# A change to a kernel

A Trainium2 kernel in raw Bass. Each change is traced through the code before it is run; then its result is given, and at the end why.

## The inputs

From the reference program:

~~~python
D_MODEL = 1024
BATCH = 1
SEQ = 128
DEPTH = 2
DEC_BATCH = 1
DEC_SEQ = 512
PAST_LEN = 128
GRID_W = 64
CHUNK = 128
EPS = 1e-6
GMLP_GROUPS = 4
GMLP_W = 256
CONV_W = 256
CONV_K = 31
RET_HEADS = 4
RET_DK = 64
RET_DV = 64
RET_W = RET_HEADS * RET_DV
MLA_HEADS = 4
MLA_Q_LORA = 192
MLA_KV_LORA = 128
MLA_NOPE = 64
MLA_ROPE = 32
MLA_V = 64
MLA_W = MLA_HEADS * MLA_V
MIX_W = GMLP_W + CONV_W + RET_W + MLA_W
ROPE_THETA = 10000.0
N_EXPERTS = 16
EXPERT_FF = 1024
EC_CAPACITY = 2
IN_SIZES = (GMLP_W, GMLP_W, CONV_W, CONV_W, RET_HEADS * RET_DK, RET_HEADS * RET_DK, RET_W, RET_W, RET_W, MLA_Q_LORA, MLA_KV_LORA, MLA_ROPE)
IN_W = sum(IN_SIZES)
F32 = jnp.float32
kernel_name = 'hybrid_prefix_diffusion_trunk'
~~~

The reference program's inputs, by name, type and shape:

~~~text
x_prompt: float32 [1, 128, 1024]
x_sample: float32 [1, 512, 1024]
cache_mla_ckv: float32 [1, 2, 128, 128]
cache_mla_kpe: float32 [1, 2, 128, 32]
state_ret: float32 [1, 2, 2, 4, 64, 64]
c: float32 [1, 1024]
c_ctx: float32 [1024]
w_mod: float32 [2, 1024, 6144]
b_mod: float32 [2, 6144]
norm1_g: float32 [2, 1024]
w_in: float32 [2, 1024, 2656]
sg_norm_g: float32 [2, 256]
sg_w: float32 [2, 4, 128, 128]
sg_b: float32 [2, 4, 128]
conv_w: float32 [2, 31, 256]
conv_b: float32 [2, 256]
conv_ln_g: float32 [2, 256]
conv_ln_b: float32 [2, 256]
conv_pw: float32 [2, 256, 256]
ret_decay_f: float32 [2, 4]
ret_decay_b: float32 [2, 4]
ret_gn_g: float32 [2, 256]
q_norm_g: float32 [2, 192]
w_uq: float32 [2, 192, 384]
kv_norm_g: float32 [2, 128]
w_ukv: float32 [2, 128, 512]
w_out: float32 [2, 1024, 1024]
norm2_g: float32 [2, 1024]
router: float32 [2, 1024, 16]
w_gate: float32 [2, 16, 1024, 1024]
w_up: float32 [2, 16, 1024, 1024]
w_down: float32 [2, 16, 1024, 1024]
final_norm_g: float32 [1024]
~~~

## The kernel

This version passes the check below. Parts that the changes do not touch are left out, as marked.

~~~python
from contextlib import ExitStack
import concourse.bass as bass
from concourse import mybir
import numpy as np
F32 = mybir.dt.float32
U32 = mybir.dt.uint32
ALU = mybir.AluOpType
ACT = mybir.ActivationFunctionType
AX = mybir.AxisListType
P = 128
D = 1024
KD = D // P
DEPTH = 2
TS, TP = 4, 1
NT = TS + TP
CTX = TS
# ... lines 17 to 21 left out
NG = GW // P
# ... lines 23 to 27 left out
QL, KL, ROPE, NOPE, QK = 192, 128, 32, 64, 96
MLA_IN = QL + KL + ROPE
EXPERTS, FF = 16, 1024
# ... lines 31 to 34 left out
STRIP = 32
SLOTS = CAPS + STRIP
GROWS = CAPS + CAPP
# ... lines 38 to 76 left out
PARTS = 4
HELD = (0, 1, 2, 5)
HELD_UNITS = [PARTS * g + i for g in HELD for i in range(PARTS - 1)]
# ... lines 80 to 86 left out
def mod_job(u):
    if u // PARTS not in HELD:
        return f"mod.{u}"
    return f"group.{u // PARTS}" if u % PARTS == PARTS - 1 else None
TOKEN_MAJOR = ("vg", "rv", "rgf", "rgb")
W_JOBS, T_JOBS, N_JOBS = [], [], []
for _s in STEPS:
    _k, _, _a = _s.partition(":")
    if _k == "mod":
        for _w, _i in mod_steps(*map(int, _a.split("-"))):
            N_JOBS += [f"modc.{_i}"] if _w == "cols" else [mod_job(_i)] if mod_job(_i) else []
    elif _k == "modc":
        N_JOBS += [f"modc.{_a}"]
    elif _k == "norm1":
        W_JOBS += [f"{_k}.w{i}" for i in range(2)]
        T_JOBS += [f"{_k}.{i}" for i in range(4, KD + 2)]
    elif _k == "in":
        W_JOBS += ["mla_a.s", "mla_a.p", "mla_b"] if _a == "mla" else [f"{_a}.s", f"{_a}.p"] if _a in TOKEN_MAJOR else [f"{_a}.0", f"{_a}.1"]
        T_JOBS += ["ktok.0", "ktok.1", "ktok.p"] if _a == "rk" else []
    elif _k == "latents":
        T_JOBS += ["cq.0", "cq.1", "cq.p", "ckv.0", "ckv.1", "kpe.0", "kpe.1"]
    elif _k == "mla_q":
        W_JOBS += ["q.0", "q.1", "q.2"]
        T_JOBS += [f"qh.{h}" for h in range(HEADS)] + ["qh.p"]
# ... lines 111 to 116 left out
    elif _k == "conv_var":
        N_JOBS += ["var"]
# ... lines 119 to 124 left out
        W_JOBS += ["g1.s", "g1.p"]
    elif _k == "retention":
        N_JOBS += [f"kv.{t}" for t in range(NT)]
        N_JOBS += [f"rs.{_t}.{_h}" for _t in range(NT) for _h in range(2)]
        T_JOBS += [f"ro.{_t}.{_h}" for _t in range(NT) for _h in range(2)]
        T_JOBS += ["yc.0", "yc.1", "yc.p"]
    elif _k == "out":
# ... lines 132 to 138 stand in the diff
        T_JOBS += ["afft.s"]
    elif _k == "tables":
        T_JOBS += ["tables"]
    elif _k == "rows_g2":
        W_JOBS += ["g2.s", "g2.p"]
    if _k in ("att", "att_end"):
        for _i in [int(_a)] if _k == "att" else range(NBLOCK, ATT_STEPS):
            if weighed_at(_i) is not None:
                N_JOBS += [f"pv.{weighed_at(_i)}"]
            if turned_at(_i) is not None:
                T_JOBS += [f"pt.{turned_at(_i)}"] + ([f"pt.{turned_at(_i)}b"] if turned_at(_i) < NBLOCK - 1 else [])
for _jobs in (W_JOBS, T_JOBS, N_JOBS):
    if len(_jobs) % 2:
        _jobs.append("spare")
OUT_TILES = (CTX, *range(TS))
# ... lines 154 to 156 left out
T_EXPERT = 2
POOL_TILES = 3
COMBINED = EXPERTS * T_EXPERT
T_MOE = COMBINED + COMBINE
LAST = EXPERTS - 1
# ... lines 162 to 172 stand in the diff
        out[name] = (at, at + n)
        at += n
    return out, at
PAT, NPARAM = spans(PARAMS)
NGAIN = PAT["bmod"][1]
CAT, NCONST = spans(CONSTS)
NSMALL = 432
KEPT = PAT["router"][1]
START = 1
class Jobs:
    def __init__(self, jobs, moe, per_expert, done, out, ahead=0):
        self.at = {j: i for i, j in enumerate(jobs)}
        self.dense, self.layer, self.expert, self.done_sem, self.out_sem = len(jobs), len(jobs) + moe, per_expert, done, out
        self.ahead = ahead
        assert len(self.at) == len(jobs) and self.layer % 2 == 0 and per_expert % 2 == 0 and ahead % 2 == 0
    def index(self, job):
        return self.at[job] if isinstance(job, str) else self.dense + job
    def buf(self, job):
        return self.index(job) % 2
    def full(self, l, job, e=0):
        return l * self.layer + e * self.expert + self.index(job) + self.ahead
    def half(self, l, job, e=0):
        return l * (self.layer // 2) + e * (self.expert // 2) + self.index(job) // 2 + self.ahead // 2
    def claim(self, pe, l, job, e=0):
        pe.wait_ge(self.out_sem[self.buf(job)], START + self.half(l, job, e))
    def finish(self, ins):
        ins.then_inc(self.done_sem, 1)
    def wait(self, eng, l, job, e=0):
        eng.wait_ge(self.done_sem, START + self.full(l, job, e) + 1)
    def take(self, ins, job):
        ins.then_inc(self.out_sem[self.buf(job)], 1)
    def taken(self, eng, l, job, e=0):
        eng.wait_ge(self.out_sem[self.buf(job)], START + self.half(l, job, e) + 1)
# ... lines 206 to 217 left out
    def start_layer(self, l, before=0):
# ... lines 219 to 223 left out
    def wait(self, n):
        self.eng.wait_ge(self.sem, self.base + n)
# ... lines 226 to 231 left out
def build(nc, io):
    ctx = ExitStack()
    with ctx:
# ... lines 235 to 238 left out
        def carve(region, at, *dims, parts=(0, P)):
            n = int(np.prod(dims))
            v = region[parts[0]:parts[1], at:at + n]
            names = " ".join(f"d{i}" for i in range(len(dims)))
            return v.rearrange(f"p ({names}) -> p {names}", **{f"d{i}": d for i, d in enumerate(dims)}) if len(dims) > 1 else v
# ... lines 244 to 251 left out
        RING = 12
        ring_r = sb("ring", RING * 2 * D)
# ... lines 254 to 256 left out
        def par(name, *dims, parts=(0, P)):
            return carve(par_r, PAT[name][0], *(dims or (PARAMS[name],)), parts=parts)
        def con(name, *dims, parts=(0, P)):
            return carve(con_r, CAT[name][0], *(dims or (CONSTS[name],)), parts=parts)
# ... lines 261 to 268 left out
        A2 = carve(sb("scale2", KD * 2), 0, KD, 2)
# ... lines 270 to 290 left out
        def room(n):
            r_at[0] += n
            assert r_at[0] <= RING * 2 * D
            return r_at[0] - n
        MLA0 = room(max(NT * MLA_IN, 3 * NTOK))
        mla = carve(ring_r, MLA0, NT, MLA_IN)
        prob = carve(ring_r, MLA0, 3, NTOK)
        LAT0 = room(HEADS * NTOK + HEADS * NKEY + 6 * GW + NKEY)
        qhT = carve(ring_r, LAT0, HEADS, NTOK, parts=(0, QK))
        khT = carve(ring_r, LAT0 + HEADS * NTOK, HEADS, NKEY)
        vall = carve(ring_r, LAT0 + HEADS * (NTOK + NKEY), 6, GW)
        ckvT = carve(ring_r, LAT0 + HEADS * (NTOK + NKEY) + 6 * GW, NKEY)
        kdk = carve(ring_r, LAT0, 2, NT, GW)
        otok = carve(ring_r, LAT0 + 2 * NT * GW, NT, 2 * GW)
        osq = carve(ring_r, LAT0 + 4 * NT * GW, NT, 2 * GW)
        QT0 = room(NG * NTOK)
        cqT = carve(ring_r, QT0, NG, NTOK)
        qT = carve(ring_r, QT0, NG, NTOK)
        UV0 = room(2 * NG * NTOK)
        uT = carve(ring_r, UV0, NG, NTOK)
        vg = carve(ring_r, UV0 + NG * NTOK, NT, GW)
        probT = carve(ring_r, UV0, 4, NTOK)
        sm = carve(ring_r, UV0, 2, 2, 2 * GW)
        GL0 = room(NG * CROW)
        glu = carve(ring_r, GL0, NG, CROW)
        csq = carve(ring_r, GL0, NG, NTOK)
        CA0 = room(NG * CVAL)
        cacc = carve(ring_r, CA0, NG, CVAL)
        zT = carve(ring_r, CA0, NG, NTOK)
        kvs = carve(ring_r, CA0, NT, 2, NG * NOPE)
        lat_sq = carve(ring_r, UV0, NT, QL + KL)
        rot_k = carve(ring_r, UV0 + NT * (QL + KL), TS, ROPE)
        rot_q = carve(ring_r, UV0, TS, HEADS, ROPE)
        CS0 = room(NG * NTOK)
        cscr = carve(ring_r, CS0, NG, NTOK)
        qdec = carve(ring_r, CS0, 2, NG, P)
        yct = carve(ring_r, CS0, NT, GW)
        KT0 = room(2 * NG * NTOK)
        kT = carve(ring_r, KT0, NG, NTOK)
        ktok = carve(ring_r, KT0 + NG * NTOK, NT, GW)
        qtok = carve(ring_r, KT0, NT, HEADS * QK)
        RV0 = room(3 * NT * GW)
        rv = carve(ring_r, RV0, NT, GW)
        gates = carve(ring_r, RV0 + NT * GW, 2, NT, GW)
        g1b = carve(h_r, 0, 2, D)
        qTd = carve(h_r, 2 * D, 2, NG, SAMPLE)
        otmp = carve(h_r, 2 * D, 2, HALFW)
        sret = carve(h_r, 2 * D + 2 * NG * SAMPLE, TS, 2, NG, NOPE)
# ... lines 339 to 346 stand in the diff
        def moe(*dims, parts=(0, P)):
            at = moe_at[0]
            moe_at[0] += int(np.prod(dims))
            assert moe_at[0] <= KD * NTOK
            return carve(h_r, at, *dims, parts=parts)
# ... lines 352 to 365 left out
        rows = xn_r[0:GROWS, 0:D]
        last_places, last_con = moe(2), moe(PROMPT)
        token_no = xn_r[:, CTX * D:CTX * D + SAMPLE]
        last_lat = xn_r[:, CTX * D + SAMPLE:CTX * D + 2 * SAMPLE]
        rows_h = nc.dram_tensor("moe_rows", (NTOK, D), F32, kind="Internal").ap()
        sums_h = nc.dram_tensor("moe_sums", (NTOK + DUMMY, D), F32, kind="Internal").ap()
# ... lines 372 to 375 left out
        T = Jobs(T_JOBS, T_MOE, T_EXPERT, sem("turned_done"), [sem("turned_out0"), sem("turned_out1")])
        N = Jobs(N_JOBS, 0, 0, sem("narrow_done"), [sem("narrow_out0"), sem("narrow_out1")])
# ... lines 378 to 404 left out
        s_out_half, s_out3, s_routed, s_tile_lg = sem("out_half_done"), sem("out3_landed"), sem("router_scaled"), sem("tile_logits_done")
# ... lines 406 to 417 left out
        def bank(R, job, rows=P):
            return {id(W): psW, id(T): psT, id(N): psN}[id(R)][0:rows, R.buf(job), :]
# ... lines 420 to 439 left out
        def _(sp):
# ... lines 441 to 497 left out
            def layer(l, more):
# ... lines 499 to 515 left out
                N.wait(sp, l, "lg.s")
# ... lines 517 to 555 left out
            sp.dma_start(stream_r[:, 0:D], io["final_g"].partition_broadcast(P)).then_inc(s_fg, 16)
# ... lines 557 to 562 left out
        def _(pe):
            mm = nc.tensor.matmul
# ... lines 565 to 655 left out
            def latents(l):
# ... lines 657 to 663 left out
                rows = [ctxt[:, t, :] for t in range(TS)] + [cache, ctxt[:, CTX, :]]
# ... lines 665 to 830 left out
            def retention(l):
# ... lines 832 to 834 left out
                for t in range(NT):
# ... lines 836 to 838 left out
                    for d in dirs:
                        for c in range(NG):
                            for half in range(2):
                                h = 2 * c + half
                                at = (d * NG + c) * 64
# ... lines 844 to 854 left out
                def ret_cross(t):
# ... lines 856 to 858 left out
                    for half in range(2):
                        T.claim(pe, l, f"ro.{t}.{half}")
                    if t == CTX:
                        return
                    for d in range(2):
                        for c in range(NG):
                            for half in range(2):
                                p = slice(half * 64, half * 64 + 64)
                                first = t == (0 if d == 0 else TS - 1)
                                st = par("s0", 2, NG, NOPE)[p, d, c, :] if first else sret[p, t, d, c, :]
                                mm(bank(T, f"ro.{t}.{half}")[:, (d * NG + c) * 64:(d * NG + c + 1) * 64], qTd[p, d, c, t * P:(t + 1) * P], st,
                                   start=(d == 0 and c == 0), stop=False)
                def ret_inner(t):
                    for half in range(2):
                        N.taken(pe, l, f"rs.{t}.{half}")
                    for half in range(2):
                        for d in range(2):
                            for c in range(NG):
                                h = 2 * c + half
                                ins = mm(bank(T, f"ro.{t}.{half}")[:, (d * NG + c) * 64:(d * NG + c + 1) * 64], sm[:, t % 2, d, half * GW + c * P:half * GW + (c + 1) * P],
                                         rv[:, t, h * 64:(h + 1) * 64], start=(t == CTX and d == 0 and c == 0), stop=(d == 1 and c == NG - 1))
                        T.finish(ins)
# ... lines 881 to 888 left out
                for t in range(NT):
                    if t < NSTREAM:
                        if t == 0:
                            W.claim(pe, l, f"o.{CTX}")
# ... lines 893 to 897 left out
                W.claim(pe, l, "o.0")
# ... lines 899 to 906 left out
            def out_part(l, t, u, chunks):
                for k in chunks:
                    ins = mm(bank(W, f"o.{t}")[:, u * GW:(u + 1) * GW], yT[:, k, t * P:(t + 1) * P], out_weights[u][:, k, :],
                             start=(u % 2 == 0 and k == OTHERS[0]), stop=(u % 2 == 1 and k == RET_CHUNKS[-1]))
                return ins
            def out_turn(l, i, half):
                t = OUT_TILES[i]
                pe.wait_ge(s_res, 2 * (l * NT + i) + half + 1)
                o = bank(T, f"xt.{t}.{half}")
                transposes(l, f"xt.{t}.{half}", [(o[:, j * P:(j + 1) * P], x[:, t, (4 * half + j) * P:(4 * half + j + 1) * P]) for j in range(4)])
            def tile_logits(l, i):
                t = OUT_TILES[i]
# ... lines 919 to 932 stand in the diff
                    ins.then_inc(s_tile_lg, 1)
            def out_proj(l):
                for j in ("yc.1", "yc.p"):
                    T.taken(pe, l, j)
                for i, t in enumerate(OUT_TILES):
                    chunks = RET_CHUNKS if i < 2 else ALL
                    if i >= 2:
# ... lines 940 to 945 stand in the diff
                    out_part(l, t, 2, chunks)
                    if i == 0:
                        pe.wait_ge(s_out3, 16 * l + 16)
                    if i == NT - 1:
                        out_turn(l, i, 0)
                    W.finish(out_part(l, t, 3, ALL))
                    if i:
                        tile_logits(l, i - 1)
# ... lines 954 to 962 stand in the diff
                    ins = mm(bank(N, "bias.r", 2)[:, 0:EXPERTS], modT[:, 3 * KD + k, :], rt[:, k, 0:EXPERTS], start=(k == 0), stop=(k == KD - 1))
                N.finish(ins)
                N.taken(pe, l, "bias.r")
                N.claim(pe, l, "bias")
                for s_ in range(2):
                    ins = mm(bank(N, "bias")[:, s_ * EXPERTS:(s_ + 1) * EXPERTS], ident[0:2, s_:s_ + 1].broadcast_to([2, P]), bias_rows[0:2, :], start=True, stop=True)
                N.finish(ins)
            def choose(l, which):
                pe.wait_ge(s_aff, 2 * l + (2 if which == "s" else 1))
                o = bank(T, f"afft.{which}", EXPERTS)
                tiles = range(TS) if which == "s" else [CTX]
                transposes(l, f"afft.{which}", [(o[:, n * P:(n + 1) * P], aff[:, t, :]) for n, t in enumerate(tiles)])
            def turn_tables(l):
                pe.wait_ge(s_chosen, l + 1)
                T.claim(pe, l, "tables")
# ... lines 978 to 983 left out
                T.finish(ins)
            def rows_g2(l):
                N.taken(pe, l, "modc.5")
                W.claim(pe, l, "g2.s")
                o = bank(W, "g2.s")
                for k in range(KD):
                    ins = nc.tensor.transpose(o[:, k * P:(k + 1) * P], modT[:, 5 * KD + k, 1:2].broadcast_to([P, P]), ident)
                W.finish(ins)
                W.claim(pe, l, "g2.p")
                o = bank(W, "g2.p")
                for j in range(QW // P):
                    for q in range(4):
                        col = modT[:, 5 * KD + q * (QW // P) + j, 0:1].broadcast_to([P, STRIP])
                        ins = mm(o[q * STRIP:(q + 1) * STRIP, j * P:(j + 1) * P], col, ident, start=True, stop=True)
                W.finish(ins)
            def turn_rows_in(l, e, ahead):
                pe.wait_ge(s_rows, (l * EXPERTS + e + ahead) * 16 + 16)
                for i in range(T_EXPERT):
                    job = ahead * T_EXPERT + i
                    T.claim(pe, l, job, e)
                    if i == 0:
                        settle(pe)
                    for k in range(4):
                        ins = nc.tensor.transpose(bank(T, job)[:, k * GROWS:(k + 1) * GROWS], rows[:, (4 * i + k) * P:(4 * i + k + 1) * P], ident[0:GROWS, 0:GROWS])
                    T.finish(ins)
            def latent_gate_up(m):
                for k in range(KD):
                    pe.wait_ge(s_slot[k], (m + 1) * 32)
                    for w in range(2):
                        for h in range(2):
                            ins = mm(psW[h * 64:(h + 1) * 64, 0, w * HALFW:(w + 1) * HALFW], xT[:, k, 0:CAPS], ring[:, k, w, h * HALFW:(h + 1) * HALFW], start=(k == 0), stop=(k == KD - 1))
                ins.then_inc(s_lat_up, 1)
            def context_gate_up(m):
                for k in range(KD):
                    for w in range(2):
                        for q in range(4):
                            ins = mm(psW[q * STRIP:(q + 1) * STRIP, 1, w * QW:(w + 1) * QW], xT[:, k, CAPS:SLOTS],
# ... lines 1021 to 1073 left out
            def combine_latent(l, tiles):
                for t in tiles:
                    for c in range(2):
# ... lines 1077 to 1084 left out
                        mm(psW[:, 0, c * HALFW:(c + 1) * HALFW], sel, ye[p, :], start=True, stop=True).then_inc(s_odd_summed, 1)
# ... lines 1086 to 1184 left out
        def _(act):
# ... lines 1186 to 1189 left out
            def norm_std(n):
                act.wait_ge(s_ss, n + 1)
                A(std, ss, ACT.Sqrt, scale=1.0 / D, bias=con("eps")).then_inc(s_std, 1)
# ... lines 1193 to 1245 left out
            def decays(l):
                A(lgt[:, 0, :], par("dec"), ACT.Exp, scale=float(np.log(2.0))).then_inc(s_dexp, 1)
                act.wait_ge(s_dec, l + 1)
                A(lgt[:, 4, :], lgt[:, 1, :], ACT.Ln).then_inc(s_dlog, 1)
            def ret_tables(l):
                act.wait_ge(s_lg, l + 1)
                lg = lgt[:, 5, :]
# ... lines 1253 to 1295 left out
            for l in range(DEPTH):
                for s in STEPS:
# ... lines 1298 to 1307 left out
                    elif kind == "in":
# ... lines 1309 to 1329 left out
                        elif arg == "vg":
                            rows_out(l, "vg", vg)
                            act.wait_ge(s_vss, l + 1)
                            A(vstd, vss, ACT.Sqrt, scale=1.0 / GW, bias=con("eps")).then_inc(s_vstd, 1)
# ... lines 1334 to 1337 left out
                        if arg == "mla":
                            act.wait_ge(s_mss, l + 1)
                            A(mstd[:, 0, :], mss[:, 0, :], ACT.Sqrt, scale=1.0 / QL, bias=con("eps"))
                            A(mstd[:, 1, :], mss[:, 1, :], ACT.Sqrt, scale=1.0 / KL, bias=con("eps")).then_inc(s_mstd, 1)
                    elif kind == "latents":
                        act.wait_ge(s_lat, l + 1)
                        act.dma_start(io["new_ckv"][0, bass.ds(l, 1)].rearrange("l p n -> (l p) n"), ctxt[:, CTX, 0:KL]).then_inc(s_ctx_out, 16)
                        act.dma_start(io["new_kpe"][0, bass.ds(l, 1)].rearrange("l p n -> (l p) n"), ctxt[:, CTX, KL:KL + ROPE]).then_inc(s_ctx_out, 16)
# ... lines 1346 to 1373 left out
                    elif kind == "conv_var":
                        out(N, l, "var", cstd, bank(N, "var")[:, 0:NT], ACT.Sqrt, bias=con("eps"))
                        W.taken(act, l, "cstd")
                        for c in range(NG):
                            A(zT[:, c, :], cscr[:, c, :], ACT.Silu, scale=par("lng")[:, c:c + 1], bias=par("lnb")[:, c:c + 1]).then_inc(s_z, 1)
# ... lines 1379 to 1389 left out
                    elif kind == "rows_g1":
                        for s_, job in ((1, "g1.s"), (0, "g1.p")):
                            out(W, l, job, g1b[:, s_, :], bank(W, job))
                    elif kind == "retention":
# ... lines 1394 to 1401 left out
                        def ret_std(t):
                            act.wait_ge(s_ovar, l * NT + t + 1)
                            A(rdev[:, t, :], rvar[:, t, :], ACT.Sqrt, scale=1.0 / NOPE, bias=con("eps")).then_inc(s_ostd, 1)
# ... lines 1405 to 1421 left out
                        turned_rows_out(l, "yc", 2 * NG, par("gng"))
# ... lines 1423 to 1425 left out
                    elif kind == "out":
                        def square(i, half):
                            t = OUT_TILES[i]
                            act.wait_ge(s_res, 2 * (l * NT + i) + half + 1)
                            c = slice(half * HALFW, (half + 1) * HALFW)
# ... lines 1431 to 1440 stand in the diff
                            A(std[:, tiles], ss[:, tiles], ACT.Sqrt, scale=1.0 / D, bias=con("eps")).then_inc(s_std2, 1)
                            act.wait_ge(s_centred, n + 1)
                            A(aff[:, tiles], aff[:, tiles], ACT.Exp).then_inc(s_lexp, 1)
                        for i, t in enumerate(OUT_TILES):
                            if i:
                                x_out(i - 1)
                            for half in range(2):
                                if 2 * i + half:
                                    act.wait_ge(s_unit_sq, 2 * (l * NT + i) + half)
                                square(i, half)
                                if i == NT - 1 and half == 0:
                                    x_out(i)
                            if i < NT - 1:
                                act.dma_start(sums_h[t * P:(t + 1) * P], x[:, t, :]).then_inc(s_x_kept, 16)
                            if i == 2:
                                routing(slice(CTX, NT), 2 * l)
                                A(root, con("eps"), ACT.Sqrt)
                        routing(slice(0, TS), 2 * l + 1)
                        act.dma_start(sums_h[t * P:(t + 1) * P], x[:, t, :]).then_inc(s_x_kept, 16)
                        act.wait_ge(s_rstd2, 2 * l + 2)
                        for t in range(NT):
                            A(xn[:, t, :], x[:, t, :], ACT.Identity, scale=rstd[:, t:t + 1]).then_inc(s_rows_ready, 1)
                        act.wait_ge(s_rows_ready, NT * l + NT)
                        settle(act)
                        act.dma_start(rows_h.rearrange("(t p) d -> p t d", p=P), xn).then_inc(s_rows_kept, 16)
                    elif kind == "rows_g2":
                        W.wait(act, l, "g2.s")
                        A(g2l[0:64], bank(W, "g2.s")[0:64, 0:HALFW], ACT.Identity)
                        W.take(A(g2l[64:P], bank(W, "g2.s")[64:P, HALFW:2 * HALFW], ACT.Identity), "g2.s")
                        out(W, l, "g2.p", g2q, bank(W, "g2.p")[:, 0:QW])
                for i, (R, jobs) in enumerate(RINGS):
                    if "spare" in R.at:
                        out(R, l, "spare", spare[:, i], bank(R, "spare")[:, 0:2])
                def gathered(e, ahead):
                    job = ahead * T_EXPERT
                    T.wait(act, l, job, e)
                    for k in range(4):
                        for s_, lo, n in ((1, 0, CAPS), (0, CAPS, CAPP)):
                            ins = A(xT[:, k, lo:lo + n], bank(T, job)[:, k * GROWS + lo:k * GROWS + lo + n], ACT.Identity,
                                    scale=A2[:, k, s_:s_ + 1], bias=modT[:, 3 * KD + k, s_:s_ + 1])
                    T.take(ins, job)
# ... lines 1482 to 1510 left out
                if l + 1 < DEPTH:
                    squares_in(l + 1)
            A(root, con("eps"), ACT.Sqrt)
            for t in range(NT):
                x_summed(DEPTH - 1, t)
                A(ring[:, t, 0, :], x[:, t, :], ACT.Square, accum_out=ss_unit[:, t, 0:1]).then_inc(s_last_sq, 1)
                act.wait_ge(s_last_sq, t + 1)
                A(std[:, t:t + 1], ss_unit[:, t, 0:1], ACT.Sqrt, scale=1.0 / D, bias=con("eps")).then_inc(s_last_std, 1)
# ... lines 1519 to 1522 left out
        def _(dve):
# ... lines 1524 to 1557 left out
            def scales(l, dst, sc, gain):
                V.scalar_tensor_tensor(dst, sc, 1.0, gain.unsqueeze(2).broadcast_to([P, KD, 2]), ALU.add, ALU.mult).then_inc(s_scale, 1)
# ... lines 1560 to 1574 left out
            def decays(l):
                dve.wait_ge(s_dexp, l + 1)
                y, u, d, z, ln, lg = (lgt[:, i, :] for i in range(6))
# ... lines 1578 to 1588 left out
                V.tensor_scalar(kd[:, HEADS:2 * HEADS], lg[:, HEADS:2 * HEADS], con("kpos")[:, 1:2], None, ALU.mult).then_inc(s_lg, 1)
            def latents(l):
# ... lines 1591 to 1609 left out
                V.tensor_tensor(ctxt[:, :, 0:KL], ctxt[:, :, 0:KL], par("kvg").unsqueeze(1).broadcast_to([P, NT, KL]), ALU.mult).then_inc(s_lat, 1)
            def rotate_queries(l):
# ... lines 1612 to 1615 left out
                for i in range(4):
                    lo, other = i * (ROPE // 4), (i ^ 1) * (ROPE // 4)
                    sin = con("sin", TS, ROPE)[:, :, lo:lo + ROPE // 4].unsqueeze(2).broadcast_to(shape)
# ... lines 1619 to 1636 left out
                            last[c] = mark(V.tensor_scalar(cacc[:, c, :], src, w[:, c, 0:1], par("convb")[:, c:c + 1], ALU.mult, ALU.add))
# ... lines 1638 to 1644 left out
            def spatial_norm(l):
# ... lines 1646 to 1653 left out
                V.tensor_tensor(vg, vg, vrstd.unsqueeze(2).broadcast_to([P, NT, GW]), ALU.mult).then_inc(s_vn, 1)
# ... lines 1655 to 1673 left out
                    W.take(V.scalar_tensor_tensor(dst, src, par("sgg")[:, c:c + 1], sgb[:, c, :].unsqueeze(1).broadcast_to([P, NT, P]), ALU.mult, ALU.add), job)
# ... lines 1675 to 1739 left out
            def centre(l, t):
# ... lines 1741 to 1743 left out
                V.scalar_tensor_tensor(heads(t), rsums[:, t, :].unsqueeze(2).broadcast_to([P, 8, NOPE]), 1.0 / NOPE, heads(t), ALU.mult, ALU.add).then_inc(s_ocen, 1)
# ... lines 1745 to 1748 left out
            def ret_finish(l, t):
                dve.wait_ge(s_ostd, l * NT + t + 1)
                link(V.reciprocal(rrstd[:, t, :], rdev[:, t, :]))
                ins = V.tensor_tensor(heads(t), heads(t), rrstd[:, t, :].unsqueeze(2).broadcast_to([P, 8, NOPE]), ALU.mult)
# ... lines 1753 to 1781 left out
            def residual(l, i, half):
                t = OUT_TILES[i]
                s_ = int(t != CTX)
# ... lines 1785 to 1792 left out
                ins = V.tensor_tensor(otmp[:, half], bank(W, f"o.{t}")[:, c], g1b[:, s_, c], ALU.mult)
                if half:
                    W.take(ins, f"o.{t}")
                    W.taken(dve, l, f"o.{t}")
                else:
                    link(ins)
                V.tensor_tensor(x[:, t, c], x[:, t, c], otmp[:, half], ALU.add).then_inc(s_res, 1)
# ... lines 1800 to 1815 stand in the diff
                n, width = 2 * l + which, len(sides)
                dve.wait_ge(s_unit_sq, 2 * (l * NT + last) + 2)
                V.tensor_reduce(ss[:, tiles], ss_unit[:, tiles, 0:2], AX.X, ALU.add).then_inc(s_ss2, 1)
                dve.wait_ge(s_std2, n + 1)
                V.reciprocal(rstd[:, tiles], std[:, tiles]).then_inc(s_rstd2, 1)
                dve.wait_ge(s_rstd2, n + 1)
# ... lines 1822 to 1825 left out
                N.take(ins, job)
                N.taken(dve, l, job)
                a = aff[:, tiles]
                def each(v):
                    return v[:, tiles].unsqueeze(2).broadcast_to([P, width, EXPERTS])
# ... lines 1831 to 1836 left out
            def choose(l, which):
                for job, lo, hi, at, cap in ((("afft.s", 0, SAMPLE, 0, CAPS), ("afft.p", SAMPLE, NTOK, CAPS, CAPP))[which],):
                    w = work[:, lo:hi]
                    T.wait(dve, l, job)
                    T.take(V.tensor_copy(w, bank(T, job, EXPERTS)[:, 0:hi - lo]), job)
                    T.taken(dve, l, job)
                    for r in range(cap // 8):
                        c = slice(at + 8 * r, at + 8 * r + 8)
# ... lines 1845 to 1853 left out
                for j, src in enumerate((found, values)):
                    lat, con_ = (spread[:, GROWS + (2 * j + i) * P:GROWS + (2 * j + i + 1) * P] for i in range(2))
                    V.tensor_copy(lat.rearrange("e (c s) -> e c s", c=2), src[:, 0:CAPS].unsqueeze(1).broadcast_to([EXPERTS, 2, CAPS]))
                    ins = V.tensor_copy(con_.rearrange("e (q s) -> e q s", q=4)[:, :, 0:CAPP], src[:, CAPS:GROWS].unsqueeze(1).broadcast_to([EXPERTS, 4, CAPP]))
                ins.then_inc(s_chosen, 1)
            def make_tables(l):
                T.wait(dve, l, "tables")
                o = bank(T, "tables")
                V.tensor_scalar(tables[0:GROWS, 0], o[0:GROWS, 0:EXPERTS], con("rows")[0:GROWS, 0:1], None, ALU.add)
                for j, step in ((1, 2.0), (2, 4.0)):
                    V.tensor_scalar(tables[:, j], o[:, j * EXPERTS:(j + 1) * EXPERTS], step, con("rows")[:, j:j + 1], ALU.mult, ALU.add)
                V.tensor_copy(last_places, o[:, EXPERTS:3 * EXPERTS].rearrange("p (a e) -> p a e", a=2)[:, :, LAST])
                T.take(V.tensor_copy(slot_gates, o[:, 3 * EXPERTS:5 * EXPERTS].rearrange("p (a e) -> p a e", a=2)), "tables")
# ... lines 1867 to 1871 left out
            def gathered(l, e, ahead):
                job = ahead * T_EXPERT + 1
                T.wait(dve, l, job, e)
                for k in range(4):
                    for s_, lo, n in ((1, 0, CAPS), (0, CAPS, CAPP)):
# ... lines 1877 to 1897 left out
            def combined(l, t):
# ... lines 1899 to 1912 left out
                for c in range(2):
# ... lines 1914 to 1919 left out
                    T.take(ins, job)
            l_ = [0]
            dve.wait_ge(s_consts, 16)
            for l in range(DEPTH):
                l_[0] = l
                chain.start_layer(l)
                for s in STEPS:
# ... lines 1927 to 1929 left out
                    elif kind == "norm1":
# ... lines 1931 to 1937 left out
                        scales(l, A1, modT[:, KD:2 * KD, :], par("n1g"))
# ... lines 1939 to 1966 left out
                    elif kind == "out":
                        N.taken(dve, l, "modc.4")
                        scales(l, A2, modT[:, 4 * KD:5 * KD, :], par("n2g"))
                        dve.wait_ge(s_yc, NT * l + NT)
                        route_weights(l)
                        for j in ("g1.s", "g1.p"):
                            W.taken(dve, l, j)
                        for i in range(NT):
                            if i:
# ... lines 1976 to 1986 stand in the diff
                chain.end_layer()
                make_tables(l)
                gathered(l, 0, 0)
                for j in ("g2.s", "g2.p"):
                    W.taken(dve, l, j)
# ... lines 1992 to 1995 left out
                if l + 1 < DEPTH:
# ... lines 1997 to 1999 left out
            def gained(t):
                combined(DEPTH - 1, t)
                if t == CTX:
                    for c in range(2):
                        T.taken(dve, DEPTH - 1, sum_job(t, c))
                V.tensor_tensor(xn[:, t, :], x[:, t, :], stream_r[:, 0:D], ALU.mult).then_inc(s_gained, 1)
# ... lines 2006 to 2018 left out
        def _(pool):
            Q = nc.gpsimd
            with pool.Fori(0, DEPTH) as l:
# ... lines 2022 to 2029 left out
                for d in range(2):
                    Q.tensor_tensor(qTd[:, d].rearrange("p c (t n) -> p c t n", t=TS), qT[:, :, 0:SAMPLE].rearrange("p c (t n) -> p c t n", t=TS),
                                    qdec[:, d].unsqueeze(2).broadcast_to([P, NG, TS, P]), ALU.mult).then_inc(s_qtd, 1)
# ... lines 2033 to 2036 left out
                for d in range(2):
                    Q.tensor_tensor(kdk[:, d].rearrange("p t (h n) -> p t h n", h=HEADS), ktok.rearrange("p t (h n) -> p t h n", h=HEADS),
                                    kd[:, d * HEADS:(d + 1) * HEADS].unsqueeze(1).unsqueeze(3).broadcast_to([P, NT, HEADS, NOPE]), ALU.mult).then_inc(s_kdk, 1)
# ... lines 2040 to 2048 left out
                N.wait(pool, l, "lg.s")
# ... lines 2050 to 2052 left out
                def gather(e):
                    Q.indirect_dma_start(rows, None, rows_h, bass.IndirectOffsetOnAxis(tables[0:GROWS, 0, e:e + 1], 0)).then_inc(s_rows, 16)
# ... lines 2055 to 2081 left out
_OUT_SHAPES = (("y_prompt", (1, PROMPT, D)), ("y_sample", (1, SAMPLE, D)), ("new_ckv", (1, DEPTH, P, KL)),
               ("new_kpe", (1, DEPTH, P, ROPE)), ("new_state", (1, DEPTH, 2, HEADS, NOPE, NOPE)))
_BIG = ("x_prompt", "x_sample", "w_mod", "w_in", "w_out", "w_gate", "w_up", "w_down")
def _constants():
    c = np.zeros((P, NCONST), np.float32)
    def put(name, v):
        lo, hi = CAT[name]
        c[:, lo:hi] = np.asarray(v, np.float32).reshape(-1, hi - lo)
    j, i = np.arange(P)[:, None], np.arange(P)[None, :]
    put("ident", np.eye(P))
    put("mean", np.full((P, P), 1.0 / GW))
    put("expo", np.concatenate([np.maximum(i - j, 0), np.maximum(j - i, 0)], 1))
    put("mask", np.concatenate([i >= j, j >= i], 1) * float(NOPE) ** -0.5)
    put("qpos", np.concatenate([np.tile(i + 1, (P, 1)), np.tile(P - i, (P, 1))], 1))
    put("kpos", np.concatenate([P - 1 - j, j], 1))
    tok = np.arange(SAMPLE)
    inv = (np.float32(10000.0) ** (-np.arange(0, ROPE // 2, 2, dtype=np.float32) / np.float32(ROPE // 2))).astype(np.float32)
    ra, ca = ((v.astype(np.float32)[:, None] * inv) for v in (tok // 64, tok % 64))
    ang = np.concatenate([ra, ra, ca, ca], 1).reshape(TS, P, ROPE).transpose(1, 0, 2)
    sign = np.repeat(np.array([-1.0, 1.0, -1.0, 1.0], np.float32), ROPE // 4)
    put("cos", np.cos(ang))
    put("sin", np.sin(ang) * sign)
    p = np.arange(P)
# ... lines 2105 to 2110 stand in the diff
    out = np.zeros((DEPTH, P, NPARAM), np.float32)
    def put(name, v, rows=slice(0, P), cols=None):
        lo, hi = PAT[name]
        lo, hi = (lo, hi) if cols is None else (lo + cols[0], lo + cols[1])
        out[:, rows, lo:hi] = v.reshape(DEPTH, -1, hi - lo)
    def columns(v):
        return v.reshape(DEPTH, -1, P).transpose(0, 2, 1)
    def everywhere(v):
        return np.repeat(v.reshape(DEPTH, 1, -1), P, axis=1)
# ... lines 2120 to 2126 stand in the diff
    put("dec", everywhere(df), cols=(0, 4))
    put("dec", everywhere(db), cols=(4, 8))
    for half in range(2):
        rows = slice(64 * half, 64 * half + 64)
        put("dec", everywhere(df[:, half::2])[:, :64], rows, (8, 10))
        put("dec", everywhere(db[:, half::2])[:, :64], rows, (10, 12))
        put("sgb", everywhere(a["sg_b"][:, half::2])[:, :64], rows)
    put("convw", a["conv_w"].reshape(DEPTH, TAPS, NG, P).transpose(0, 3, 2, 1))
    put("sgw", a["sg_w"].transpose(0, 3, 1, 2))
    put("pw", a["conv_pw"].reshape(DEPTH, NG, P, GW).transpose(0, 2, 1, 3))
    put("qg", everywhere(a["q_norm_g"]))
    put("kvg", everywhere(a["kv_norm_g"]))
    put("wuq", a["w_uq"][:, 0:P], cols=(0, HEADS * QK))
    put("wuq", a["w_uq"][:, P:QL], slice(0, QL - P), (HEADS * QK, 2 * HEADS * QK))
    put("wukv", a["w_ukv"])
    put("cache", a["cache_mla_ckv"][0], cols=(0, KL))
    put("cache", a["cache_mla_kpe"][0], cols=(KL, KL + ROPE))
    put("s0", a["state_ret"][0].reshape(DEPTH, 2, NG, P, NOPE).transpose(0, 3, 1, 2, 4))
    return out
def kernel(**inputs):
    import concourse.bacc as bacc
    from concourse.bass_utils import run_bass_kernel_spmd
    a = {k: np.ascontiguousarray(v) for k, v in inputs.items()}
    arrays = {k: a[k] for k in _BIG}
    cond = np.zeros((P, KD, STRIP), np.float32)
    cond[:, :, 0:2] = np.stack([a["c_ctx"], a["c"][0]]).reshape(2, KD, P).transpose(2, 1, 0)
    arrays["cond"] = cond.reshape(P, KD * STRIP)
# ... lines 2154 to 2162 left out
~~~

## The check

Each version is built for the chip and then run in the instruction-level simulator with its race detector on. The run must end, and the outputs must be finite and agree with the reference within bounds. A version can fail by a data race, a semaphore race, a deadlock, NaN or inf, wrong values, a read of memory that it has not written, or a refusal by the build. The simulator fills memory that was never written with NaN and refuses most reads of bytes that still belong to an earlier tile.

## Change 1, to the kernel above

~~~diff
--- before.py
+++ after.py
@@ -132,7 +132,7 @@
         W_JOBS += [f"o.{_t}" for _t in (CTX, *range(TS))]
         T_JOBS += [f"xt.{_t}.{_h}" for _t in (CTX, 0, 1) for _h in range(2)] + ["afft.p"]
         T_JOBS += [f"xt.{_t}.{_h}" for _t in (2, 3) for _h in range(2)]
-        N_JOBS += ["lg.p", "lg.s"]
+        N_JOBS += [f"lq.{CTX}", "lg.p", "lq.0", "lg.s", "lq.1", "lq.2", "lq.3"]
     elif _k == "router_bias":
         N_JOBS += ["bias.r", "bias"]
     elif _k == "choose":
@@ -162,11 +162,11 @@
 LAST_JOB = {("in", g): (f"{g}.p" if g in TOKEN_MAJOR else f"{g}.1") for g in IN_AT}
 LAST_JOB[("in", "mla_a")], LAST_JOB[("in", "mla_b")] = "mla_a.p", "mla_b"
 LAST_JOB.update({("out", i): f"o.{TS - 1}" for i in range(NSTREAM)})
-PARAMS = dict(n1g=KD, n2g=KD, bmod=48, router=KD * STRIP, sgg=NG, convb=NG, lng=NG, lnb=NG, gng=NG, dec=12,
+PARAMS = dict(n1g=KD, n2g=KD, bmod=48, router=KD * EXPERTS, sgg=NG, convb=NG, lng=NG, lnb=NG, gng=NG, dec=12,
               convw=NG * TAPS, sgb=NG * P, sgw=HEADS * P, pw=NG * GW, qg=QL, kvg=KL, wuq=2 * HEADS * QK,
               wukv=HEADS * 2 * NOPE, cache=KL + ROPE, s0=2 * NG * NOPE)
 CONSTS = dict(ident=P, mean=P, expo=2 * P, mask=2 * P, qpos=2 * P, kpos=2, cos=TS * ROPE,
-              sin=TS * ROPE, eps=1, strips=2 * PARTS, rows=3)
+              sin=TS * ROPE, eps=1, strips=2 * PARTS, rows=3, fold=EXPERTS)
 def spans(sizes):
     out, at = {}, 0
     for name, n in sizes.items():
@@ -339,8 +339,9 @@
         TAIL_SLOT = 10
         out3 = carve(ring_r, UV0, KD, GW)
         x_turned = carve(ring_r, TAIL_SLOT * 2 * D, 2, KD, P)
-        routed = carve(ring_r, (TAIL_SLOT + 1) * 2 * D, 2, KD, EXPERTS)
-        squares = carve(ring_r, (TAIL_SLOT + 1) * 2 * D + 2 * KD * EXPERTS, D)
+        routed = carve(ring_r, (TAIL_SLOT + 1) * 2 * D, 2, KD, STRIP)
+        squares = carve(ring_r, (TAIL_SLOT + 1) * 2 * D + 2 * KD * STRIP, D)
+        logit_parts = carve(ring_r, (TAIL_SLOT + 1) * 2 * D + 2 * KD * STRIP + D, 2, P)
         OUT3_SLOTS = range(UV0 // (2 * D), (UV0 + KD * GW - 1) // (2 * D) + 1)
         masks = carve(ring_r, GL0, 2, 2, NG * P)
         moe_at = [0]
@@ -919,14 +920,20 @@
                 s_ = int(t != CTX)
                 for half in range(2):
                     T.taken(pe, l, f"xt.{t}.{half}")
-                if i < 2:
-                    N.claim(pe, l, "lg.s" if s_ else "lg.p")
                 if i == 0:
                     pe.wait_ge(s_routed, l + 1)
-                at = t * EXPERTS if s_ else 0
+                N.claim(pe, l, f"lq.{t}")
                 for k in range(KD):
-                    ins = mm(bank(N, "lg.s" if s_ else "lg.p")[:, at:at + EXPERTS], x_turned[:, i % 2, k, :], routed[:, s_, k, :],
-                             start=(i < 2 and k == 0), stop=(t >= TS - 1 and k == KD - 1))
+                    q = k % PARTS
+                    ins = mm(bank(N, f"lq.{t}")[q * STRIP:(q + 1) * STRIP, 0:P], routed[:, s_, k, :], x_turned[:, i % 2, k, :], start=(k < PARTS), stop=(k >= PARTS))
+                N.finish(ins)
+            def fold_logits(l, i):
+                t = OUT_TILES[i]
+                job, at = ("lg.p", 0) if t == CTX else ("lg.s", t * EXPERTS)
+                N.taken(pe, l, f"lq.{t}")
+                if i < 2:
+                    N.claim(pe, l, job)
+                ins = mm(bank(N, job)[:, at:at + EXPERTS], logit_parts[:, i % 2, :], con("fold"), start=(i < 2), stop=(t >= TS - 1))
                 if t >= TS - 1:
                     N.finish(ins)
                 else:
@@ -940,6 +947,8 @@
                         W.claim(pe, l, f"o.{t}")
                     out_part(l, t, 0, chunks)
                     out_part(l, t, 1, chunks).then_inc(s_out_half, 1)
+                    if i > 1:
+                        fold_logits(l, i - 2)
                     if i:
                         out_turn(l, i - 1, 0)
                         out_turn(l, i - 1, 1)
@@ -954,9 +963,11 @@
                     if i == 3:
                         choose(l, "p")
                 out_turn(l, NT - 1, 1)
+                fold_logits(l, NT - 2)
                 tile_logits(l, NT - 1)
+                fold_logits(l, NT - 1)
             def router_bias(l):
-                rt = par("router", KD, STRIP)
+                rt = par("router", KD, EXPERTS)
                 N.taken(pe, l, "modc.3")
                 N.claim(pe, l, "bias.r")
                 for k in range(KD):
@@ -1431,10 +1442,8 @@
                             A(squares[:, c], x[:, t, c], ACT.Square, accum_out=ss_unit[:, t, half:half + 1]).then_inc(s_unit_sq, 1)
                         def x_out(i):
                             t = OUT_TILES[i]
-                            if i == 2:
-                                N.wait(act, l, "lg.p")
-                            elif i > 2:
-                                act.wait_ge(s_tile_lg, l * TS - l + i - 2)
+                            if i >= 2:
+                                N.wait(act, l, f"lq.{OUT_TILES[i - 2]}")
                             out(T, l, f"xt.{t}.0", x_turned[:, i % 2, 0:4, :].rearrange("p k n -> p (k n)"), bank(T, f"xt.{t}.0"))
                         def routing(tiles, n):
                             act.wait_ge(s_ss2, n + 1)
@@ -1800,16 +1809,24 @@
             def x_out(l, i):
                 t = OUT_TILES[i]
                 T.wait(dve, l, f"xt.{t}.1")
-                if i == 2:
-                    N.wait(dve, l, "lg.p")
-                elif i > 2:
-                    dve.wait_ge(s_tile_lg, l * TS - l + i - 2)
+                if i >= 2:
+                    N.wait(dve, l, f"lq.{OUT_TILES[i - 2]}")
                 T.take(V.tensor_copy(x_turned[:, i % 2, 4:8, :].rearrange("p k n -> p (k n)"), bank(T, f"xt.{t}.1")), f"xt.{t}.1")
+            def parts_out(l, i):
+                t = OUT_TILES[i]
+                if i >= 2:
+                    if OUT_TILES[i - 2] == CTX:
+                        N.wait(dve, l, "lg.p")
+                    else:
+                        dve.wait_ge(s_tile_lg, (TS - 1) * l + i - 2)
+                N.wait(dve, l, f"lq.{t}")
+                N.take(V.tensor_copy(logit_parts[:, i % 2, :], bank(N, f"lq.{t}")[:, 0:P]), f"lq.{t}")
             def route_weights(l):
-                rt = par("router", KD, STRIP)[:, :, 0:EXPERTS]
+                rt = par("router", KD, EXPERTS)
                 dve.wait_ge(s_scale, 2 * l + 2)
+                V.memset(routed[:, :, :, EXPERTS:STRIP], 0.0)
                 for s_ in range(2):
-                    ins = V.tensor_tensor(routed[:, s_], rt, A2[:, :, s_:s_ + 1].broadcast_to([P, KD, EXPERTS]), ALU.mult)
+                    ins = V.tensor_tensor(routed[:, s_, :, 0:EXPERTS], rt, A2[:, :, s_:s_ + 1].broadcast_to([P, KD, EXPERTS]), ALU.mult)
                 ins.then_inc(s_routed, 1)
             def affinity(l, which):
                 tiles, sides, job, last = ((slice(CTX, NT), [CTX], "lg.p", 0), (slice(0, TS), range(TS), "lg.s", NT - 1))[which]
@@ -1976,11 +1993,13 @@
                                 x_out(l, i - 1)
                             for half in range(2):
                                 residual(l, i, half)
-                            if i == 2:
+                            if i:
+                                parts_out(l, i - 1)
+                            if i == 3:
                                 affinity(l, 0)
-                            if i == 3:
                                 choose(l, 1)
                         x_out(l, NT - 1)
+                        parts_out(l, NT - 1)
                         affinity(l, 1)
                     elif kind == "choose":
                         choose(l, 0)
@@ -2105,6 +2124,7 @@
     q, slot = p // STRIP, p % STRIP
     put("rows", np.stack([SAMPLE * (p >= CAPS), p // CAPS, q + 4 * np.where(slot < CAPP, SAMPLE, NTOK + slot - CAPP)], 1))
     put("strips", np.stack([p == STRIP * q_ + c_ for q_ in range(PARTS) for c_ in range(2)], 1))
+    put("fold", p[:, None] % STRIP == np.arange(EXPERTS)[None, :])
     put("eps", np.full((P, 1), EPS))
     return c
 def _params(a):
@@ -2120,7 +2140,7 @@
     for name, key in (("n1g", "norm1_g"), ("n2g", "norm2_g"), ("bmod", "b_mod"), ("sgg", "sg_norm_g"), ("convb", "conv_b"),
                       ("lng", "conv_ln_g"), ("lnb", "conv_ln_b"), ("gng", "ret_gn_g")):
         put(name, columns(a[key]))
-    rt = np.zeros((DEPTH, P, KD, STRIP), np.float32)
+    rt = np.zeros((DEPTH, P, KD, EXPERTS), np.float32)
     rt[..., 0:EXPERTS] = a["router"].reshape(DEPTH, KD, P, EXPERTS).transpose(0, 2, 1, 3)
     put("router", rt)
     df, db = a["ret_decay_f"], a["ret_decay_b"]
~~~

### Trace

1. The hunks in order.
 - N_JOBS for "out": two jobs become seven, `lq.4, lg.p, lq.0, lg.s, lq.1, lq.2, lq.3` (CTX = 4). This moves N indices, and with them the psN buffer and the N semaphores' counts.
 - PARAMS: `router` goes from 8·32 to 8·16 columns. CONSTS: `fold` adds 16.
 - Carving: `routed` is padded to STRIP, `squares` is shifted, and `logit_parts` [2, 128] is new, all in ring slot 11.
 - `tile_logits` writes four quadrants of `lq.t`. The new `fold_logits` multiplies by `fold` into `lg.p` or `lg.s`.
 - `out_proj` calls `fold_logits` for tiles i-2, then the last two. `router_bias` takes the narrower view.
 - ACT `x_out` and DVE `x_out` wait on `lq`. DVE `parts_out` is new. `route_weights` zeroes the padding.
 - The DVE out loop gains `parts_out(l, i - 1)`, and `affinity(l, 0)` moves from i == 2 to i == 3.
 - `_constants` and `_params` are filled for the new shapes.

2. Does slot 11 hold the new layout? `routed` is 2·8·32 = 512 floats, `squares` 1024, `logit_parts` 2·128 = 256. The sum is 1792, within the slot's 2·D = 2048. Parameters shrink by 128 columns and constants grow by 16, so space does not become a concern.

3. Are the new operands legal? In `tile_logits` the stationary operand `routed[:, s_, k, :]` is [128, 32] and the moving one is [128, 128], so the output is 32 partitions × 128 columns at partition 32q, q = k % 4. That is a column tile at 0/32/64/96. `start=(k < PARTS)` opens each quadrant once, at k = 0..3, and k = 4..7 add. The Trainium skill's PSUM page makes zero regions bank × quadrant on trn2, so the four groups in one bank do not clear one another.

4. Are all bytes of `routed` written? Columns 16..31 come from `V.memset(routed[:, :, :, EXPERTS:STRIP], 0.0)` and columns 0..15 from the two `tensor_tensor`s. The increment of `s_routed` sits on the last product only. PE waits only for that increment; the memset is earlier on the same queue. VectorE is described as strict FIFO with a drain between ops, so the memset is done ahead, though whether the race detector accepts this is not printed. It stays a minor open point.

5. Fold arithmetic: `fold[p, e]` is 1 where p % 32 == e, so `logit_parts.T @ fold` sums the four quadrants' row e, with tokens on the output partitions. Rows 16..31 of each strip meet zeros in `fold`. For `lg.s`, i = 1 starts the bank (tile 0, columns 0..15), and later tiles overwrite at columns whose bits are clear. The values would be right.

6. Job numbering. Let a be the N index of `lq.4`. Then lg.p = a+1, lq.0 = a+2, lg.s = a+3, lq.1 = a+4, lq.2 = a+5, lq.3 = a+6. `buf` is index % 2, so lg.p, lg.s and lq.2 share one buffer. `claim` waits for `out_sem[buf] >= START + half(job)`, and `half(a+3) = half(a+1) + 1`. The claim of lg.s is therefore met only once lg.p has been taken, since `taken` of lg.p is that same value.

7. PE by hand, layer 0.
 - i = 1: out_turn(0), then tile_logits(0) claims and finishes lq.4.
 - i = 2: fold_logits(0) waits for lq.4 taken, claims lg.p and finishes it. Then out_turn(1), and tile_logits(1) finishes lq.0. N's done count past START is now a+3.
 - i = 3: `out_part(l, t, 1, ...)`, then fold_logits(1): `N.taken(pe, l, "lq.0")`, then `N.claim(pe, l, "lg.s")`, because i < 2. After that would come out_turn(2), `W.finish` of o.2 and tile_logits(2).

8. DVE by hand.
 - i = 1: x_out(0), the residual of tile 0, parts_out(0) takes lq.4.
 - i = 2: x_out(1), the residual of tile 1 (OUT_TILES[2] = 1), parts_out(1) waits for lq.0 (done ≥ START + a+3, met) and takes it. There is no affinity here any more.
 - i = 3: x_out(l, 2) begins with `T.wait(dve, l, f"xt.{t}.1")`, t = 1. That job is produced by out_turn(l, 2, 1). Then residual(3), parts_out(2), and only then `affinity(l, 0)`, which holds `N.take(ins, job)` for lg.p.

9. Does anything else take lg.p sooner? The take sits in `affinity`, called with which = 0 only under `if i == 3`. ACT waited on lg.p before but never took it, and its wait is now on `lq`. So PE at i = 3 waits for lg.p taken, while DVE at i = 3 waits for xt.1.1, which PE issues only after that claim. PE issues its stream in order, so `out_turn(l, 2, ...)` cannot pass the claim. The two wait for each other for ever. The diff prints `if i > 1: fold_logits(l, i - 2)` ahead of `if i: out_turn(l, i - 1, 0)`, so no hidden line stands between them.

10. Could the out semaphore reach the value otherwise? Each take adds 1 to the buffer of its job. lq.4, lq.0 and lq.1 are in the other buffer, of parity a. lq.2 and lq.3 come later on PE. No other increment for this buffer is due.

11. A second knot lies behind it. `finish` counts in call order, but lg.s (a+3) is finished only in fold_logits(4), after lq.1, lq.2 and lq.3. After lq.1 the done count would be START + a+4, whereas `N.wait(dve, l, "lq.1")` asks START + a+5. fold_logits(2) waits for that take, and so does the rest of PE.

12. A third follows: lq.2 (a+5) shares the buffer of lg.s, so its claim asks for lg.s taken, while lg.s is still accumulating until fold_logits(4). The index order puts an open accumulation in the middle of a two-buffer rotation.

13. `s_tile_lg` gets its counts from folds 1, 2 and 3: three per layer, matching `(TS - 1) * l + i - 2` for i = 3 and 4. That part is consistent but never reached.

14. Weighing: the circle of step 9 depends on no timing and is met in the first layer, at the fourth output tile. Steps 11 and 12 would each stop the program too, but later. The possible finding of step 4 is minor beside a certain stop. The forecast is a deadlock between the tensor queue's claim of `lg.s` and the vector queue's wait for `xt.1.1`.

Verdict before the run: it deadlocks (chance of passing: 3 in 100).

### Result

The version deadlocked.

~~~text
DeadlockException: Deadlock detected!
simulate(): machine quiescent with 14 timeline(s) still parked — deadlock:
  Core 0: PE waits for ACT, ACT waits for DVE, DVE waits for PE.
  The program has branches, so an instruction said to be still to come may never run.
  Core 0: PE is stuck at I-2266 (Matmult, kernel.py:936): narrow_out0 (Sem107) is 23 and must be >= 24. ACT I-5607 (Activation, kernel.py:1200) would add 1, but comes 31 instructions after I-5566, where ACT is stuck; 29 more instructions would add to it.
  Core 0: ACT is stuck at I-5566 (Activation, kernel.py:1450): out_squares_added (Sem197) is 0 and must be >= 1. DVE I-6825 (TensorReduce, kernel.py:1835) would add 1, but comes 10 instructions after I-6809, where DVE is stuck; 3 more instructions would add to it.
  Core 0: DVE is stuck at I-6809 (EventSemaphor
~~~

## Trying a fix

Step 9 found it: `narrow_out0` at 23 of 24 is the untaken `lg.p`. ACT lacks `out_squares_added`, which `affinity` supplies; the DVE line is cut. This repair also opens `lg.s` after every `lq` job, curing steps 11 and 12.

~~~diff
--- before.py
+++ after.py
@@ -133,5 +133,5 @@
         T_JOBS += [f"xt.{_t}.{_h}" for _t in (CTX, 0, 1) for _h in range(2)] + ["afft.p"]
         T_JOBS += [f"xt.{_t}.{_h}" for _t in (2, 3) for _h in range(2)]
-        N_JOBS += [f"lq.{CTX}", "lg.p", "lq.0", "lg.s", "lq.1", "lq.2", "lq.3"]
+        N_JOBS += [f"lq.{CTX}", "lg.p", "lq.0", "lq.1", "lq.2", "lq.3", "lg.s"]
     elif _k == "router_bias":
         N_JOBS += ["bias.r", "bias"]
@@ -342,5 +342,5 @@
         routed = carve(ring_r, (TAIL_SLOT + 1) * 2 * D, 2, KD, STRIP)
         squares = carve(ring_r, (TAIL_SLOT + 1) * 2 * D + 2 * KD * STRIP, D)
-        logit_parts = carve(ring_r, (TAIL_SLOT + 1) * 2 * D + 2 * KD * STRIP + D, 2, P)
+        logit_parts = carve(ring_r, (TAIL_SLOT + 1) * 2 * D + 2 * KD * STRIP + D, PARTS, P)
         OUT3_SLOTS = range(UV0 // (2 * D), (UV0 + KD * GW - 1) // (2 * D) + 1)
         masks = carve(ring_r, GL0, 2, 2, NG * P)
@@ -934,5 +934,5 @@
                 if i < 2:
                     N.claim(pe, l, job)
-                ins = mm(bank(N, job)[:, at:at + EXPERTS], logit_parts[:, i % 2, :], con("fold"), start=(i < 2), stop=(t >= TS - 1))
+                ins = mm(bank(N, job)[:, at:at + EXPERTS], logit_parts[:, i % PARTS, :], con("fold"), start=(i < 2), stop=(t >= TS - 1))
                 if t >= TS - 1:
                     N.finish(ins)
@@ -948,6 +948,6 @@
                     out_part(l, t, 0, chunks)
                     out_part(l, t, 1, chunks).then_inc(s_out_half, 1)
-                    if i > 1:
-                        fold_logits(l, i - 2)
+                    if i == 2:
+                        fold_logits(l, 0)
                     if i:
                         out_turn(l, i - 1, 0)
@@ -964,7 +964,7 @@
                         choose(l, "p")
                 out_turn(l, NT - 1, 1)
-                fold_logits(l, NT - 2)
                 tile_logits(l, NT - 1)
-                fold_logits(l, NT - 1)
+                for i in range(1, NT):
+                    fold_logits(l, i)
             def router_bias(l):
                 rt = par("router", KD, EXPERTS)
@@ -1815,11 +1815,6 @@
             def parts_out(l, i):
                 t = OUT_TILES[i]
-                if i >= 2:
-                    if OUT_TILES[i - 2] == CTX:
-                        N.wait(dve, l, "lg.p")
-                    else:
-                        dve.wait_ge(s_tile_lg, (TS - 1) * l + i - 2)
                 N.wait(dve, l, f"lq.{t}")
-                N.take(V.tensor_copy(logit_parts[:, i % 2, :], bank(N, f"lq.{t}")[:, 0:P]), f"lq.{t}")
+                N.take(V.tensor_copy(logit_parts[:, i % PARTS, :], bank(N, f"lq.{t}")[:, 0:P]), f"lq.{t}")
             def route_weights(l):
                 rt = par("router", KD, EXPERTS)
@@ -1996,6 +1991,7 @@
                             if i:
                                 parts_out(l, i - 1)
+                            if i == 2:
+                                affinity(l, 0)
                             if i == 3:
-                                affinity(l, 0)
                                 choose(l, 1)
                         x_out(l, NT - 1)
~~~

Claims and finishes now follow the index order. `affinity(l, 0)` takes `lg.p` before `lq.1` claims its buffer, and `lg.s` opens after `lq.2` is taken. Four `logit_parts` fill slot 11 exactly, 512 + 1024 + 512 = 2048; tile 3 reuses the first after `lg.p`. The odd job count, which toggles the left-out spare handling, and left-out users of slot 11 or `router` are the remaining risks, moderate together. Chance of passing: 77 in 100.

The patched version passed the check.

The run confirms that the patched order completes with right values; it was not run on a chip. The patch cures the fault. It gives up folding tiles 0 and 1 between the output products: those folds, and tile 2's, which stood just ahead of the last `tile_logits`, now wait behind it. The forecast lists the odd job count as a risk, but change 1 already had seven jobs, and `_jobs.append("spare")` and ACT's output of `spare` are printed; only the tensor side of that job and slot 11's users rested on left-out lines. The `s_tile_lg` increments keep no printed wait and could go if no left-out line waits on them. No run tested a hunk alone.

## Why change 1 failed

`claim` asks for every earlier take in the job's buffer, because `half` steps once per two jobs. Before the change `lg.p` and `lg.s` were neighbours in different buffers, and `affinity(l, 0)` ran at i == 2. Change 1 put both jobs in one buffer and moved the take of `lg.p` behind DVE's wait for `xt.1.1`, which PE issues only after its claim of `lg.s`. Moving `affinity(l, 0)` to i == 3 also closed a circle with ACT's `routing` at i == 2, which stands ahead of the `xt.1.0` take that `lq.1` needs. These waits are in the program, so a chip would hang too (not run).

The trace in hindsight. The forecast was right. Steps 6 to 9 decided it, and their numbers recount. The message agrees on PE, and its DVE line is cut, so DVE's place at `x_out(l, 2)` rests on the code. It shows ACT stuck as well, which the trace never examined: `routing` at i == 2 is a further circle. Step 10's "No other increment for this buffer is due" is false as worded: 30 instructions would still add, none able to come first. The patched version keeps step 4's memset, so the simulator accepts it. Steps 11 and 12 hold in the failing version; the patched version has neither, since `lg.s` now follows all `lq` jobs.

To carry over. When jobs are inserted into a two-buffer rotation, recompute which earlier job each claim now waits for, and check that its take does not stand behind work the claiming engine issues later. When a consumer moves to a later trip, check every engine that waits on its increments.
